# A change to a kernel

A Trainium2 kernel in Tile. Each change is traced through the code before it is run; then its result is given, and at the end why.

## The inputs

From the reference program:

~~~python
D_MODEL = 1024
BATCH = 1
SEQ = 1024
DEPTH = 2
GRID_W = 64
HEAD_DIM = 64
N_HEADS_TOTAL = D_MODEL // HEAD_DIM
GROUP_HEADS = N_HEADS_TOTAL // 4
GROUP_KV_HEADS = GROUP_HEADS // 2
GQA_GROUP = GROUP_HEADS // GROUP_KV_HEADS
MIX_WIDTH = 4 * GROUP_HEADS * HEAD_DIM
ROPE_THETA = 10000.0
NORM_EPS = 1e-6
Q_BLOCK = 128
NEG_INF = -1e30
NA_WIN_ROWS = 8
NA_WIN_COLS = 16
MLA_Q_RANK = D_MODEL // 4
MLA_KV_RANK = D_MODEL // 8
MLA_NOPE = HEAD_DIM
MLA_ROPE = HEAD_DIM // 2
MLA_V = HEAD_DIM
SW_WINDOW = 128
D_FF = 2816
CONV_W = 3
SPLIT_SIZES = (
    GROUP_HEADS * HEAD_DIM, GROUP_HEADS * HEAD_DIM, GROUP_HEADS * HEAD_DIM,
    MLA_Q_RANK, MLA_KV_RANK, MLA_ROPE,
    GROUP_HEADS * HEAD_DIM, GROUP_KV_HEADS * HEAD_DIM, GROUP_KV_HEADS * HEAD_DIM,
    GROUP_HEADS * HEAD_DIM, GROUP_KV_HEADS * HEAD_DIM, GROUP_KV_HEADS * HEAD_DIM,
)
IN_COLS = sum(SPLIT_SIZES)
kernel_name = 'hybrid_parallel_head_group_encoder'
_drawn_inputs = setup_inputs
def setup_inputs(seed: int = 0) -> dict:
    key = jax.random.key(seed)
    ks = jax.random.split(key, 20)
    f32 = jnp.float32
    def dense(k, shape, fan_in):
        return jax.random.normal(k, shape, f32) * fan_in ** -0.5
    def gain(k, n):
        return 1.0 + 0.05 * jax.random.normal(k, (DEPTH, n), f32)
    return {
        'x': jax.random.normal(ks[0], (BATCH, SEQ, D_MODEL), f32),
        'mix_pre_gain': gain(ks[1], D_MODEL),
        'w_in': dense(ks[2], (DEPTH, D_MODEL, IN_COLS), D_MODEL),
        'na_rpb': 0.1 * jax.random.normal(ks[3], (DEPTH, GROUP_HEADS, 2 * NA_WIN_ROWS - 1, 2 * NA_WIN_COLS - 1), f32),
        'mla_q_gain': gain(ks[4], MLA_Q_RANK),
        'mla_w_uq': dense(ks[5], (DEPTH, MLA_Q_RANK, GROUP_HEADS * (MLA_NOPE + MLA_ROPE)), MLA_Q_RANK),
        'mla_kv_gain': gain(ks[6], MLA_KV_RANK),
        'mla_w_ukv': dense(ks[7], (DEPTH, MLA_KV_RANK, GROUP_HEADS * (MLA_NOPE + MLA_V)), MLA_KV_RANK),
        'ax_q_gain': gain(ks[8], HEAD_DIM),
        'ax_k_gain': gain(ks[9], HEAD_DIM),
        'sw_sink': 0.5 * jax.random.normal(ks[10], (DEPTH, GROUP_HEADS), f32),
        'w_out': dense(ks[11], (DEPTH, MIX_WIDTH, D_MODEL), MIX_WIDTH),
        'mix_post_gain': gain(ks[12], D_MODEL),
        'ffn_pre_gain': gain(ks[13], D_MODEL),
        'w_up': dense(ks[14], (DEPTH, D_MODEL, 2 * D_FF), D_MODEL),
        'conv_w': dense(ks[15], (DEPTH, CONV_W, 2 * D_FF), CONV_W),
        'conv_b': 0.01 * jax.random.normal(ks[16], (DEPTH, 2 * D_FF), f32),
        'w_down': dense(ks[17], (DEPTH, D_FF, D_MODEL), D_FF),
        'ffn_post_gain': gain(ks[18], D_MODEL),
    }
def setup_inputs(seed=0):
    import zlib
    import numpy as np
    out = dict(_drawn_inputs(seed))
    spreads = {}
    factors = {'mla_q_gain': 3.096,
     'ax_q_gain': 4.402,
     'ax_k_gain': 4.307,
     'sw_sink': 8.0,
     'conv_b': 4.428}
    for name, (base, spread) in spreads.items():
        noise = np.random.default_rng([zlib.crc32(name.encode()), seed]).standard_normal(out[name].shape)
        drawn = base * np.exp(spread * noise) if base else spread * noise
        out[name] = jnp.asarray(drawn.astype(out[name].dtype))
    for name, factor in factors.items():
        out[name] = (out[name] * factor).astype(out[name].dtype)
    return out
~~~

## The kernel

This version passes the check below. Parts that the changes do not touch are left out, as marked.

~~~python
import math
from contextlib import ExitStack, nullcontext
import numpy as np
import concourse.bass as bass
import concourse.tile as tile
from concourse import mybir
from concourse._compat import with_exitstack
F32 = mybir.dt.float32
F32R = mybir.dt.float32r
AF = mybir.ActivationFunctionType
ALU = mybir.AluOpType
AX = mybir.AxisListType
PSUM = bass.MemoryType.PSUM
DRAM = bass.MemoryType.DRAM
D = 1024
S = 1024
NT = S // 128
NK = D // 128
DEPTH = 2
GRID_W = 64
D_FF = 2816
NFF = D_FF // 128
# ... lines 23 to 27 left out
C_Q = 1184
D_Q = 1696
P_A, P_B, P_BKR, P_C, P_D = 0, 6, 13, 14, 18
NPIECE = 22
def r32(ap):
    return ap.bitcast(F32)
P = dict(
# ... lines 35 to 45 left out
NP, NPT = 6, 5
class Kernel:
# ... lines 48 to 51 left out
    def rstd(self, out, mean, n=1):
        nc = self.nc
        nc.gpsimd.tensor_scalar(out=out, in0=mean, scalar1=EPS, scalar2=None, op0=ALU.add)
        return nc.gpsimd.tensor_tensor(out=out, in0=out, in1=self.mhalf.to_broadcast([128, n]), op=ALU.pow)
    def stat(self, n, name):
        return self.sm.tile([128, n], F32, tag=f"st{n}", name=name)
    def setup(self):
        nc, tc, ctx = self.nc, self.tc, self.ctx
        cp = self.cp = ctx.enter_context(tc.tile_pool(name="const", bufs=1))
        dr = self.dr = ctx.enter_context(tc.tile_pool(name="dram", bufs=1, space=DRAM))
        self.wp = ctx.enter_context(tc.tile_pool(name="wp", bufs=1))
        self.sm = ctx.enter_context(tc.tile_pool(name="small", bufs=8))
        self.big = ctx.enter_context(tc.tile_pool(name="big", bufs=1))
        self.banks = {}
        self.psp = ctx.enter_context(tc.tile_pool(name="ps", bufs=1, space=PSUM))
        self.mhalf = cp.tile([128, 1], F32, name="mhalf", tag="mhalf")
# ... lines 68 to 73 stand in the diff
        self.idr = cp.tile([128, 128], F32R, name="idr", tag="idr")
    def setup_gains(self, sp):
        nc = self.nc
        t = sp.tile([2 * DEPTH * NK, 128], F32, name="gct", tag="gct")
        for e, g in enumerate((self.mix_pre_gain, self.ffn_pre_gain)):
            nc.sync.dma_start(t[e * DEPTH * NK:(e + 1) * DEPTH * NK], g.rearrange("l (k p) -> (l k) p", p=128))
        nc.sync.dma_start(self.idf, self.c_ident)
        nc.vector.tensor_copy(self.idr, self.idf)
        n = 2 * DEPTH * NK
        ps = self.ps1([128, n], F32, "gcp")
        nc.tensor.transpose(ps, t, self.idf[:n, :n])
        nc.vector.tensor_copy(self.gcol.rearrange("p a l k -> p (a l k)"), ps)
    def setup_rest(self, sp):
# ... lines 87 to 90 left out
        self.rpb = self.dr.tile([nb + 128], F32, name="rpb", tag="rpb")
        zero = sp.tile([1, 64], F32, name="zero", tag="zero")
        nc.vector.memset(zero, 0.0)
        nc.sync.dma_start(self.rpb[0:64].unsqueeze(0), zero)
        nc.sync.dma_start(self.rpb[nb + 64:nb + 128].unsqueeze(0), zero)
        rt = sp.tile([DEPTH * 60, 2, 31], F32, name="rt", tag="rt")
        nc.sync.dma_start(rt[:, 0], self.na_rpb.rearrange("l h r c -> (l h r) c"))
        for nm, src in (("band", self.c_bandmask), ("colmask", self.c_colmask), ("rowmask", self.c_rowmask)):
            t = cp.tile(list(src.shape), F32, name=nm, tag=nm)
            nc.sync.dma_start(t, src)
            setattr(self, nm, t)
        self.cw = cp.tile([128, DEPTH, 4, 44], F32, name="cw", tag="cw")
        taps = []
        for l in range(DEPTH):
            for g in range(2):
                t = sp.tile([88, 128], F32, name="cwt", tag="cwt", bufs=2 * DEPTH)
                for e in range(2):
                    i = 2 * g + e
                    src = self.conv_w[l, i] if i < 3 else self.conv_b[l]
                    nc.sync.dma_start(t[44 * e:44 * e + 44], src.rearrange("(j p) -> j p", p=128))
# ... lines 111 to 120 left out
        return self.psp.tile(shape, dtype, tag="p1", name=name, bufs=2)
    def half(self, bank, whole=False):
        if bank not in self.banks:
            self.banks[bank] = dict(t=self.psp.tile([128, 512], F32, tag=bank, name=bank), n=0, last=None)
        b = self.banks[bank]
        if whole:
            return b["t"]
        b["n"] += 1
        return b["t"][:, b["n"] % 2 * 256:b["n"] % 2 * 256 + 256]
    def begin(self, bank):
        last = self.banks[bank]["last"] if bank else None
        return self.tc.issue_after(last.ins) if last else nullcontext()
    def through(self, bank, ins):
        if bank:
            self.banks[bank]["last"] = ins
    def ps2(self, name):
        return self.psp.tile([128, 1024], F32, tag="p2", name=name, bufs=2)
    def raw_weights(self, pieces, k0, kn, name):
        W = sum(p.shape[1] for p in pieces)
        raw = self.wp.tile([128, kn, W], F32, tag="raw", name=f"raw_{name}", bufs=2)
        c = 0
        for p in pieces:
            w = p.shape[1]
            self.nc.sync.dma_start(raw[:, :, c:c + w],
                                   p[k0 * 128:(k0 + kn) * 128, :].rearrange("(k p) c -> p k c", p=128))
            c += w
        return raw
    def split_weights(self, raw, name, pool=None, tag="whl", bufs=6, gain=None, into=None):
        nc, pool = self.nc, pool or self.wp
        if gain is not None and raw.shape[1] == NK:
            nc.gpsimd.tensor_tensor(out=raw, in0=raw, in1=gain.unsqueeze(2).to_broadcast(list(raw.shape)), op=ALU.mult)
            gain = None
        hi, lo = into or (pool.tile(list(raw.shape), F32R, tag=tag, name=f"w{e}_{name}", bufs=bufs) for e in ("hi", "lo"))
        if gain is None:
            nc.scalar.copy(hi, raw)
            nc.vector.tensor_tensor(out=lo, in0=raw, in1=r32(hi), op=ALU.subtract)
        else:
            for k in range(raw.shape[1]):
                nc.scalar.mul(hi[:, k, :], raw[:, k, :], gain[:, k:k + 1])
                nc.vector.scalar_tensor_tensor(out=lo[:, k, :], in0=raw[:, k, :], scalar=gain[:, k:k + 1],
                                               in1=r32(hi[:, k, :]), op0=ALU.mult, op1=ALU.subtract)
        return hi, lo
    def load_weights(self, pieces, k0, kn, name, *where, gain=None, into=None):
        if gain is not None:
            gain = gain[:, k0:k0 + kn]
        return self.split_weights(self.raw_weights(pieces, k0, kn, name), name, *where, gain=gain, into=into)
    def mm3(self, out, pairs, start=True, stop=True):
        nc = self.nc
        n = len(pairs)
        for i, ((ah, al), (bh, bl)) in enumerate(pairs):
            nc.tensor.matmul(out, ah, bh, start=start and i == 0, stop=False)
            nc.tensor.matmul(out, ah, bl, start=False, stop=False)
            last = nc.tensor.matmul(out, al, bh, start=False, stop=stop and i == n - 1)
        return last
    def bcast(self, pool, src, name, tag, bufs=1):
        n = src.shape[0]
        t = pool.tile([128, n], F32, tag=tag, name=name, bufs=bufs)
        self.nc.sync.dma_start(t, src.partition_broadcast(128))
        return t
    def transpose_split(self, src, hi, lo, n, tag):
        nc = self.nc
        for g in range(0, n, 4):
            m = min(4, n - g)
            pt = self.ps1([128, 4, 128], F32, f"pt_{tag}_{g}")
            for j in range(m):
                nc.tensor.transpose(pt[:, j, :], src[:, (g + j) * 128:(g + j + 1) * 128], self.idf)
            nc.scalar.copy(hi[:, g:g + m, :], pt[:, :m, :])
            nc.vector.tensor_tensor(out=lo[:, g:g + m, :], in0=pt[:, :m, :], in1=r32(hi[:, g:g + m, :]),
                                    op=ALU.subtract)
    def share(self, i, dtype, name, shape=(NK, 512)):
        return self.big.tile([128, *shape], dtype, tag=f"g{i}", name=name)
    def split_tiles(self, name):
        return [tuple(self.share(b + e, F32R, f"{name}_{b}{e}") for e in range(2)) for b in (2, 0)]
    @staticmethod
    def tok(h, t):
        return [x[:, :, (t % 4) * 128:(t % 4 + 1) * 128] for x in h[t // 4]]
    def row(self, ring, name):
        pool, tag, bufs = ring
        return pool.tile([128, D], F32, tag=tag, name=name, bufs=bufs)
    def square(self, junk, x, tag, y=None, gain=None, eng=None):
        nc = self.nc
        ms, rs = self.stat(1, f"ms_{tag}"), self.stat(1, f"rs_{tag}")
        nc.scalar.activation(junk, x, AF.Square, scale=1.0 / 32.0, accum_out=ms)
        with self.tc.issue_after(self.rstd(rs, ms).ins):
            if y is not None:
                (eng or nc.gpsimd).tensor_tensor(out=y, in0=y, in1=gain, op=ALU.mult)
        return rs
    def leave(self, xt, y, rs, dst, t):
        nc = self.nc
        nc.vector.scalar_tensor_tensor(out=xt, in0=y, scalar=rs, in1=xt, op0=ALU.mult, op1=ALU.add)
        nc.sync.dma_start(dst[t * 128:(t + 1) * 128, :], xt)
    def load_x(self, ring, src, t, name):
        xt = self.row(ring, name)
# ... lines 214 to 235 left out
    def table(self, pool, nm, n, name, tag="aux", bufs=4):
# ... lines 237 to 240 left out
    def first_proj(self, l, h):
# ... lines 242 to 250 left out
        with tc.tile_pool(name=f"lr{l}", bufs=1) as pool:
            self.ap = pool
            todo = [(i, t) for i in range(4) for t in range(NT)]
            late = []
            def window():
                i, t = todo.pop(0)
                f, nx = units[i], units[i + 1] if i < 3 else None
                bank = None if l and i == 0 and t % 3 else "ob"
# ... lines 259 to 291 left out
            for t, xt in enumerate(xts):
                xn = self.row((self.wp, "kq"[t % 2] + "s", 1), f"xn0_{t}")
                rs = self.square(xn, xt, f"h0_{t}")
# ... lines 295 to 321 left out
            def down(t):
                ps = self.ps1([128, 512], F32, f"b{l}_{t}") if t % 2 else self.half("pb", True)
                with self.begin(None if t % 2 else "pb"):
                    last = self.mm3(ps[:, :416], [([x[:, k, :] for x in self.tok(h, t)], ws[k]) for k in range(NK)])
                self.through(None if t % 2 else "pb", last)
                return ps
# ... lines 328 to 344 left out
            def up(t, c):
                ps = self.ps2(f"u{l}_{t}")
                self.mm3(ps[:, :384], [([x[:, k, :] for x in c], uq[k]) for k in range(2)])
                self.mm3(ps[:, 512:], [([x[:, 2, :] for x in c], ukv)])
                pv = ps[:, :384].rearrange("p (h c) -> p h c", c=96)
                st = pool.tile([128, 896], F32, tag="st", name=f"sb{l}_{t}", bufs=2)
                nc.scalar.mul(st[:, :256].rearrange("p (h c) -> p h c", c=64), pv[:, :, :64], B_SCALE)
                pe = pool.tile([128, 128], F32, tag="pe", name=f"pe{l}_{t}", bufs=2)
                nc.scalar.mul(pe.rearrange("p (h c) -> p h c", c=32), pv[:, :, 64:], B_SCALE)
                self.rope(pool, st[:, 256:384], pe, tab[:, :, t], 4, 1, 16, f"qpe{l}_{t}")
                nc.scalar.copy(st[:, 384:].rearrange("p (e h c) -> p e h c", e=2, c=64),
                               ps[:, 512:].rearrange("p (h e c) -> p e h c", e=2, c=64))
                self.store_z(t, P_B, st)
# ... lines 358 to 371 left out
    def proj_unit(self, l, h, kind, u):
# ... lines 373 to 380 left out
        ws = {}
        def raw(k):
            ws["raw", k] = self.raw_weights(pieces, k, 4, f"w{kind}{l}_{u}_{k}")
        def split(k):
            a, b = self.split_weights(ws["raw", k], f"w{kind}{l}_{u}_{k}", gain=self.gcol[:, 0, l, k:k + 4])
            for j in range(4):
                ws[k + j] = a[:, j, :], b[:, j, :]
        def part(ps, t, k, bank):
            with self.begin(bank if k == 0 else None):
                last = self.mm3(ps, [([x[:, k, :] for x in self.tok(h, t)], ws[k])], start=k == 0, stop=k == NK - 1)
            if k == NK - 1:
                self.through(bank, last)
        def store(t, ps):
# ... lines 394 to 401 left out
            else:
                z = pool.tile([128, 192], F32, tag="t", name=f"z{tag}", bufs=self.nt)
                c = pool.tile([128, 192], F32, tag="t", name=f"cn{tag}", bufs=self.nt)
                ms, rs = self.stat(3, f"cms{tag}"), self.stat(3, f"crs{tag}")
# ... lines 406 to 425 left out
        return dict(raw=raw, split=split, part=part, store=finish, rest=rest)
    def mix(self, l, h, x_src, x_dst):
        nc, tc = self.nc, self.tc
        with tc.tile_pool(name=f"mix{l}", bufs=1) as pool:
# ... lines 430 to 446 left out
            for i, (kind, u) in enumerate((("a", 0), ("a", 1), ("a", 2))):
# ... lines 448 to 453 left out
                for t in range(NT):
                    x = {}
                    def part(k, f=f, t=t, x=x, bank=None if i == 0 and t % 3 and t < 6 else "pb"):
                        if k == 0:
                            x["ps"] = self.half(bank) if bank else self.ps2(f"p{l}_{t}")[:, :256]
                        f["part"](x["ps"], t, k, bank)
# ... lines 460 to 463 left out
            def bias():
                self.bias = self.share(3, F32, f"bias{l}", (4, S))
            put(P["OD"] + P["OL0"] - .05, bias)
            for kind, s0, s1 in (("d", P["OD"], P["OC"]), ("c", P["OC"], P["OB"]), ("b", P["OB"], P["OE"])):
# ... lines 468 to 470 left out
                put(s0 + P["OR"], f["raw"])
                put(s0 + P["OS"], f["split"])
                todo = [(t, i) for t in range(NT) for i in range(2)]
                for x, (t, i) in enumerate(todo):
                    at = s0 + (s1 - s0) * x / len(todo)
                    put(at, lambda f=f, t=t, i=i: f["mm"](t, i))
                    put(at + P["OA"], lambda f=f, t=t, i=i: f["add"](t, i))
            t0 = 0.0
            for slot in range(-16, 4 * n):
                m = slot // 4
                kind = hs[max(m, 0)]["kind"]
                ln = P["L" + kind.upper()]
                for x, f in fill.get(slot, []):
                    self.at(t0 + x * ln, f)
                if slot >= 0:
                    self.gather(hs[m], slot % 4, t0, ln)
                for m in range(n):
                    d = int(hs[m]["kind"] in "da")
                    k = slot + 1 + d - 4 * m
                    if 0 <= k < 4:
                        self.score(hs[m], k, t0, ln)
                    k = slot + 5 + d - 4 * m
                    if 0 <= k < 4:
                        st = preps[m]
                        st = st[len(st) * k // 4:len(st) * (k + 1) // 4]
                        for j, f in enumerate(st):
                            for dt, ff in f:
                                self.at(t0 + ((P["PRA"] if hs[m]["kind"] == "a" else P["PR"]) + P["PRS"] * j / len(st)) * ln + dt, lambda ff=ff, hd=hs[m]: (ff(), hd.update(left=hd["left"] - 1)))
                for m in range(n):
                    if slot == 4 * m - dict(d=8, c=6, b=5, a=6)[hs[m]["kind"]]:
                        self.at(t0, hs[m]["load"])
                t0 += ln
            nh = self.tail(l, x_src, x_dst, t0)
            self.emit()
        return nh
    def tail(self, l, x_src, x_dst, t0):
        nc, pool = self.nc, self.ap
# ... lines 508 to 514 stand in the diff
            nc.sync.dma_start(self.post, self.mix_post_gain[l].partition_broadcast(128))
        self.at(t0 - 8.8 * ln, begin)
        for c in range(2):
            self.at(t0 - 4 * ln + 1, lambda c=c: f["load"](c))
        self.at(t0 - (64 - P["OE"]) * ln - 4, f["raw"])
        self.at(t0 - (64 - P["OE"]) * ln + 1.5, f["split"])
        self.at(t0 - 4 * ln + 1, gains)
        def tile(t, T):
            x = {}
            tag = f"{l}_{t}"
            def load():
                x["xt"] = self.load_x((self.wp, "z", 3), x_src, t, f"xo{tag}")
            def mm(i):
                f["mm"](t, i)
            def add(i):
                f["add"](t, i)
                x["y"] = self.y[t // 4][:, t % 4, :]
            def junk(name):
                return self.wp.tile([128, NT, 128], F32R, tag="qs", name=f"{name}{tag}", bufs=1).rearrange("p a b -> p (a b)")
            def ms1():
                x["rs"] = self.square(r32(junk("jk")), x["y"], f"p{tag}", x["y"], self.post, None if t == 5 else nc.vector)
            def xnew():
                self.leave(x["xt"], x["y"], x["rs"], x_dst, t)
                x["new"] = 1
            def ms2():
                assert x["new"] == 1
                x["new"] = 2
# ... lines 542 to 554 stand in the diff
                self.at(T + dt, g)
            return split
        T, Ts, splits = 0, [], []
        for t in range(NT):
            T = max(t0 - (3 - t // 2) * ln + P["T0"], T + P["TP"])
            Ts.append(T)
# ... lines 561 to 567 stand in the diff
        for _, _, f in sorted(self.events, key=lambda e: e[:2]):
            f()
    def out_group(self, l, kind):
        nc = self.nc
        ov = self.oT.rearrange("(g k p) s -> g p k s", p=128, k=2)
        g = "abcd".index(kind)
        tag = f"{kind}{l}"
        ws = {}
        def begin():
            assert all(self.ow.get((kind, i)) == 4 for i in range(2 if kind == "a" else 4))
            if kind == "d":
                self.y = [self.share(i, F32, f"y{l}_{i}", (4, S)) for i in range(2)]
            if kind == "a":
                ws["x"] = [[self.reg["K"][:, e, :] for e in range(2)], self.o1]
            else:
                if kind == "d":
                    self.o = self.share(2, F32R, f"o{l}", (2, 2, S))
                ws["x"] = [(self.o[:, k, 0], self.o[:, k, 1]) for k in range(2)]
        def load(c):
            if c == 0:
                begin()
            assert kind in "ad" or all(("bcd"["bcd".index(kind) + 1], "mm", 4 * c + t) in self.ow for t in range(4))
            cols = slice(c * 512, c * 512 + 512)
            for k, (hi, lo) in enumerate(ws["x"]):
                if kind == "a" and k == 1:
                    break
                raw = self.bias[:, 3, (c if kind == "a" else k) * 512:][:, :512]
                nc.sync.dma_start(raw, ov[g, :, k, cols])
                nc.vector.tensor_copy(hi[:, cols], raw)
                nc.gpsimd.tensor_tensor(out=lo[:, cols], in0=raw, in1=r32(hi[:, cols]), op=ALU.subtract)
        def raw():
            ws["raw"] = [self.raw_weights([self.w_out[l][:, i * 512:(i + 1) * 512]], 2 * g, 2, f"wo{tag}_{i}")
                         for i in range(2)]
        def split():
            ws["w"] = [self.split_weights(x, f"wo{tag}_{i}") for i, x in enumerate(ws["raw"])]
        def mm(t, i):
            self.ow[kind, "mm", t] = 1
            bank = None if i else "pb"
# ... lines 606 to 608 left out
            with self.begin(bank):
                last = self.mm3(ps, [([x[:, t * 128:(t + 1) * 128] for x in ws["x"][k]], [x[:, k, :] for x in ws["w"][i]])
                                     for k in range(2)])
            self.through(bank, last)
        def add(t, i):
            ps = ws["ps", t, i]
            y = self.y[t // 4][:, t % 4, i * 512:(i + 1) * 512]
            if kind == "d":
                nc.scalar.copy(y, ps)
            else:
                nc.vector.tensor_tensor(out=y, in0=y, in1=ps, op=ALU.add)
        return dict(load=load, raw=raw, split=split, mm=mm, add=add)
    def slot(self, kind, n):
        i = self.rot.get(kind, 0)
        self.rot[kind] = i + 1
        return self.reg[kind][:, i % n, :]
# ... lines 625 to 631 left out
    def prep(self, hd):
# ... lines 633 to 642 left out
        def load():
            for x in (pq, pk, pv) if new_kv else (pq,):
                self.zload(x)
            if kind == "b" and i == 0:
                assert self.zw[P_B + 2] == NT
                self.qpe = pool.tile([128, NT, 128], F32, tag="aux", name=f"qpe{tag}", bufs=4)
                nc.sync.dma_start(self.qpe, self.z[P_B + 2])
                self.kr = self.wp.tile([128, NT, 32], F32, tag="stage", name=f"kr{tag}", bufs=2)
                nc.sync.dma_start(self.kr, self.z[P_BKR, :, :, 0:32])
        hd["load"] = load
        def begin():
            s = hd["qs"] = self.wp.tile([128, NT, 128], F32R, tag="qs", name=f"qs{tag}", bufs=1)
            self.split_tok(s, self.pieces[pq][:, :, cq:cq + 64])
            hd["Q"] = self.slot("Q", 2)
            if new_kv:
                ks = hd["ks"] = self.wp.tile([128, NT, 128], F32R, tag="ks", name=f"ks{tag}", bufs=1)
                self.split_tok(ks, self.pieces[pk][:, :, ck:ck + 64])
                hd["K"] = [self.slot("K", 4) for _ in range(2)]
            else:
                hd["K"], hd["V"] = hd["prev"]["K"], hd["prev"]["V"]
                assert hd["prev"]["left"] == 0
                hd["vok"] = hd["prev"]["vok"]
            hd["ops"] = [(hd["Q"], hd["K"][0]), (hd["Q"], hd["K"][1])]
# ... lines 666 to 693 left out
        if new_kv:
            def val():
                V = hd["V"] = self.slot("V", 2).rearrange("p (t c) -> p t c", c=128)
# ... lines 697 to 706 left out
        hi, lo = order.index(0), order.index(1)
# ... lines 708 to 728 left out
        for half in range(2):
# ... lines 730 to 734 left out
        I = self.ap.tile([128, 10, 64], F32, tag="aux", name=f"bi{l}_{h}", bufs=4)
# ... lines 736 to 746 left out
    def score(self, hd, pair, t0, ln):
# ... lines 748 to 750 left out
        def tile(j, t):
# ... lines 752 to 802 left out
            def norm():
# ... lines 804 to 807 left out
                if kind == "d":
                    nc.vector.tensor_tensor(out=st["sum"], in0=st["sum"], in1=st["es"], op=ALU.add)
                    nc.vector.reciprocal(st["rr"], st["sum"])
                    if st["pd"][0].shape == x["p"].shape:
                        both = st["p"].rearrange("p (a b) -> p a b", b=512)[:, :, :n]
                        todo = [(both, st["rr"].unsqueeze(2).to_broadcast([128, 2, n]))]
                    else:
                        todo = [(p, st["rr"][:, e:e + 1].to_broadcast(list(p.shape))) for e, p in st["pd"].items()]
                else:
                    nc.vector.reciprocal(rr, st["sum"][:, j:j + 1])
                    todo = [(x["p"], rr.to_broadcast([128, n]))]
# ... lines 819 to 830 left out
    def gather(self, hd, pair, t0, ln):
# ... lines 832 to 843 left out
        both = [k for k in order if k in kts(q0) and k in kts(q0 + 1)]
# ... lines 845 to 848 left out
        rows, other = slice(0, 64), slice(64, 128)
        if late and hd["i"] == 3:
            rows, other = other, rows
        def chunk(i, t):
# ... lines 853 to 859 left out
                    nc.tensor.transpose(pt[:, j, :], st["P"][q, k], self.idf)
                x["sp"] = [pool.tile([128, 4, 128], F32R, tag="PT", name=f"PT{e}_{tag}_{i}", bufs=NPT) for e in "hl"]
            def hi():
                x["hi"] = 1
                nc.scalar.copy(x["sp"][0][:, :n], x["pt"][:, :n])
            def lo():
# ... lines 866 to 869 left out
            def pv(e):
# ... lines 871 to 875 left out
                while j < n:
# ... lines 877 to 881 left out
                    with self.begin("ob" if start else None):
                        last = nc.tensor.matmul(o[:, c:c + w * 128], hd["V"][:, k, :],
                                                x["sp"][e][:, j:j + w].rearrange("p a b -> p (a b)"),
                                                start=start, stop=stop)
                    if stop:
                        self.through("ob", last)
                    j += w
            self.at(t, tr)
            self.at(t + 0.11 * n + P["HI"], hi)
            self.at(t + 0.22 * n + P["LO"], lo)
# ... lines 892 to 897 left out
        def low():
            st["bot"] = pool.tile([128, 256], F32, tag="bot", name=f"bot_{tag}", bufs=2)
            nc.scalar.copy(st["bot"][rows], st["o"][other, :256])
        def end():
            bot, cols = st["bot"][rows], slice(pair * 256, pair * 256 + 256)
            nc.vector.tensor_tensor(out=bot, in0=st["o"][rows, :256], in1=bot, op=ALU.add)
            self.ow[kind, hd["i"]] = self.ow.get((kind, hd["i"]), 0) + 1
            self.ow[kind, hd["i"], pair] = 1
            if not late:
                nc.sync.dma_start(self.oT[head * 64:(head + 1) * 64, cols], bot)
                return
            hi, lo = (x[rows, cols] for x in self.o1)
            nc.scalar.copy(hi, bot)
# ... lines 911 to 942 stand in the diff
                else:
                    return nc.vector.tensor_tensor(out=y[t][:, cols], in0=y[t][:, cols], in1=ps, op=ALU.add)
            def product(ps, gs, ws, t, i, **flags):
                self.mm3(ps, [([x[:, t * 128:(t + 1) * 128] for x in g], [x[:, 0, i * 512:i * 512 + 512] for x in w])
# ... lines 947 to 975 stand in the diff
            def tile(t, T):
                x, tag = {}, f"f2{l}_{t}"
                fin = last and t == NT - 1
                def mm(k0, k1):
                    if k0 == 0:
                        if t % 3 < 2 and not fin:
                            ps = self.ps2(f"y{tag}")
                            x["ps"] = [ps[:, :512], ps[:, 512:]]
                            x["out"] = [(slice(0, D), ps)]
                        else:
                            x["ps"] = [self.ps1([128, 512], F32, f"y{tag}_{i}") for i in range(2)]
                            x["out"] = [(slice(i * 512, i * 512 + 512), x["ps"][i]) for i in range(2)]
                    for i in range(2):
                        product(x["ps"][i], pend[1][k0:k1], pend[2][k0:k1], t, i, start=k0 == 0, stop=k1 == 3)
                def adds():
                    for cols, ps in x["out"]:
                        added[t] = add(False, t, cols, ps)
                def junk():
                    return self.wp.tile([128, D], F32, tag="ks", name=f"jk{tag}")
                def leave():
                    x["xt"] = self.load_x((self.wp, "z", 3), x_src, t, f"xf{l}_{t}")
                    x["rs"] = self.square(junk(), y[t], f"p{tag}", y[t], gain)
                def half(i):
                    if i == 0:
                        x["xt"] = self.load_x((self.wp, "z", 3), x_src, t, f"xf{l}_{t}")
                        x["ms"], x["rs"] = self.stat(2, f"ms_{tag}"), self.stat(1, f"rs_{tag}")
                        x["yg"] = y[0]
                        x["jk"] = junk()
                    cols, ps = x["out"][i]
                    added[t] = add(False, t, cols, ps)
                    nc.scalar.activation(x["jk"][:, cols], y[t][:, cols], AF.Square, scale=1.0 / 32.0,
                                         accum_out=x["ms"][:, i:i + 1])
                    nc.vector.tensor_tensor(out=x["yg"][:, cols], in0=y[t][:, cols], in1=gain[:, cols], op=ALU.mult)
                def finish():
                    ms = x["ms"]
                    nc.gpsimd.tensor_tensor(out=ms[:, 0:1], in0=ms[:, 0:1], in1=ms[:, 1:2], op=ALU.add)
                    self.rstd(x["rs"], ms[:, 0:1])
                    for cols, _ in x["out"]:
                        xt = x["xt"][:, cols]
# ... lines 1015 to 1022 left out
                def xn():
                    nc.scalar.mul(y[t], x["xt"], x["rs"])
                def split():
                    self.transpose_split(y[t], *self.tok(nh, t), 8, tag)
# ... lines 1027 to 1041 left out
    def run(self):
# ... lines 1043 to 1045 left out
        src = self.x
        for l in range(self.depth):
# ... lines 1048 to 1051 left out
            dst = self.out if l == self.depth - 1 else self.xs[2 * l + 1]
            h = self.ffn(l, h, self.xs[2 * l], dst)
            src = dst
@with_exitstack
def encoder(ctx: ExitStack, tc: tile.TileContext, args, depth=DEPTH):
    Kernel(ctx, tc, dict(args, depth=depth)).run()
# ... lines 1058 to 1073 left out
    for nm, angs in (("mla", [_angles(t, 32)]), ("ax", [_angles(t // GRID_W, 32), _angles(t % GRID_W, 32)]),
                     ("full", [_angles(t, 64)])):
# ... lines 1076 to 1104 left out
~~~

## The check

Each version is built for the chip and then run in the instruction-level simulator with its race detector on. The run must end, and the outputs must be finite and agree with the reference within bounds. A version can fail by a data race, a semaphore race, a deadlock, NaN or inf, wrong values, a read of memory that it has not written, or a refusal by the build. The simulator fills memory that was never written with NaN and refuses most reads of bytes that still belong to an earlier tile. Tile gives a tile its slot at its first write; tiles of one tag take their slots in the order in which the code first writes them, while other ready work may be reordered; a deadlock over slots is found when the kernel is built.

## Change 1, to the kernel above

~~~diff
--- before.py
+++ after.py
@@ -68,6 +68,7 @@
         nc.vector.memset(self.mhalf, -0.5)
         self.z = dr.tile([NPIECE, 128, NT, 128], F32, name="z", tag="z")
         self.oT = dr.tile([D, S], F32, name="oT", tag="oT")
+        self.gate = dr.tile([NFF, 128, S], F32, name="gate", tag="gate")
         self.xs = [dr.tile([S, D], F32, name=f"xs{i}", tag=f"xs{i}") for i in range(2 * DEPTH - 1)]
         self.gcol = cp.tile([128, 2, DEPTH, NK], F32, name="gcol", tag="gcol")
         self.idf = cp.tile([128, 128], F32, name="idf", tag="idf")
@@ -508,7 +509,7 @@
         f = self.out_group(l, "a")
         def begin():
             self.o1 = [pool.tile([128, S], F32R, tag="aux", name=f"o1{e}{l}", bufs=4) for e in "hl"]
-        nh = [None, None]
+        ops, rows = {}, {}
         ln = P["LA"]
         def gains():
             self.post = pool.tile([128, D], F32, tag="aux", name=f"post{l}", bufs=4)
@@ -542,13 +543,18 @@
                 x["rs"] = self.square(r32(junk("jf")), x["xt"], f"f{tag}")
             def xn():
                 assert x["new"] == 2
-                x["xn"] = x["y"] if t < 4 else self.row((pool, "P", NP), f"xn{tag}")
-                nc.scalar.mul(x["xn"], x["xt"], x["rs"])
+                nc.scalar.mul(x["y"], x["xt"], x["rs"])
+                rows[t] = x["y"]
             def split():
-                b = t // 4
-                if nh[b] is None:
-                    nh[b] = tuple(self.share(2 - 2 * b + e, F32R, f"f{l}_{b}{e}") for e in range(2))
-                self.transpose_split(x["xn"], *self.tok(nh, t), 8, f"f{tag}")
+                if not ops:
+                    for nm, i in (("B11", 2), ("B21", 3)):
+                        w = self.share(i, F32R, f"f{nm}{l}", (2, 4, 512))
+                        ops[nm] = w[:, 0], w[:, 1]
+                    ops["B22"] = tuple(self.wp.tile([128, 4, 512], F32R, tag=f"r{i}", name=f"fB22{i}{l}") for i in "QV")
+                for nm, c in (("B11", 0), ("B21", 512)) if t % 2 == 0 else (("B22", 512),):
+                    self.operand(ops[nm], t // 2, rows[t][:, c:c + 512], f"f{nm}{tag}")
+                if t % 2:
+                    self.token_sums(rows[t - 1], rows[t])
             self.at(max(T - 8, Ts[t - 3] + 11) if t > 2 else T - 8, load)
             for dt, g in ((0, lambda: mm(0)), (0.8, lambda: add(0)), (0.9, lambda: mm(1)), (1.7, lambda: add(1)), (P["M1"], ms1),
                           (P["X1"], xnew), (P["M2"], ms2), (P["X2"], xn)):
@@ -561,7 +567,15 @@
             splits.append(tile(t, T))
         for t, g in enumerate(splits):
             self.at(max(Ts[t] + 12, t0 + P["TS"] + t * P["TT"]) if t < 4 else Ts[7] + P["TU"] + (t - 4) * P["TT"], g)
-        return nh
+        return ops, rows
+    def operand(self, dst, i, src, tag):
+        self.transpose_split(src, *(x[:, :, i * 128:(i + 1) * 128] for x in dst), 4, tag)
+    def token_sums(self, e, o):
+        nc = self.nc
+        e0, e1, o0, o1 = e[:, :512], e[:, 512:], o[:, :512], o[:, 512:]
+        for out, a, b, op in ((o1, o1, o0, ALU.subtract), (o0, o0, e0, ALU.subtract), (e0, o1, e0, ALU.add),
+                              (e1, e1, e0, ALU.subtract)):
+            nc.gpsimd.tensor_tensor(out=out, in0=a, in1=b, op=op)
     def at(self, t, f):
         self.events.append((t, len(self.events), f))
     def emit(self):
@@ -911,32 +925,145 @@
             nc.vector.tensor_tensor(out=lo, in0=bot, in1=r32(hi), op=ALU.subtract)
         self.at(tp + P["LOW"], low)
         self.at(tp + P["END"], end)
+    def gated(self, l, ops, rows):
+        nc, tc = self.nc, self.tc
+        with tc.tile_pool(name=f"fu{l}", bufs=1, reuse_waits="tile") as pool:
+            for nm in ("T1", "T2", "T4"):
+                w = pool.tile([128, 2, 4, 512], F32R, tag=nm, name=f"f{nm}{l}")
+                ops[nm] = w[:, 0], w[:, 1]
+            w = self.wp.tile([128, 2, 4, 512], F32R, tag="rK", name=f"fT3{l}")
+            ops["T3"] = w[:, 0], w[:, 1]
+            for i in range(4):
+                e, o = rows[2 * i], rows[2 * i + 1]
+                for nm, r, c in (("T2", e, 0), ("T1", o, 0), ("T3", o, 512), ("T4", e, 512)):
+                    self.operand(ops[nm], i, r[:, c:c + 512], f"f{nm}{l}_{i}")
+            more = self.share(0, F32R, f"more0{l}", (4, 1024)), self.share(1, F32R, f"more1{l}", (2, 1024))
+            slots = [None] * 6 + [more[0][:, i] for i in range(4)] + [more[1][:, i] for i in range(2)]
+            n = [0]
+            def slot(name):
+                x = slots[n[0] % len(slots)]
+                n[0] += 1
+                return self.wp.tile([128, D], F32R, tag="whl", name=name, bufs=6) if x is None else x
+            def weights(j):
+                g, v = (self.raw_weights([self.w_up[l][:, e * D_FF + j * 128:][:, :128]], 0, NK, f"wu{l}_{j}_{e}")
+                        for e in range(2))
+                for x in (g, v):
+                    nc.gpsimd.tensor_tensor(out=x, in0=x, in1=self.gcol[:, 1, l].unsqueeze(2).to_broadcast([128, NK, 128]),
+                                            op=ALU.mult)
+                q = self.wp.tile([128, NK, 128], F32, tag="qs", name=f"sums{l}_{j}")
+                def tt(out, a, b, op):
+                    nc.gpsimd.tensor_tensor(out=out, in0=a, in1=b, op=op)
+                def split(x, nm):
+                    k = x.shape[1]
+                    if k == NK:
+                        hi, lo = (slot(f"w{nm}{e}{l}_{j}").rearrange("p (k c) -> p k c", c=128) for e in "hl")
+                    else:
+                        both = slot(f"w{nm}{l}_{j}").rearrange("p (e k c) -> p e k c", e=2, c=128)
+                        hi, lo = both[:, 0], both[:, 1]
+                    nc.scalar.copy(hi, x)
+                    nc.vector.tensor_tensor(out=lo, in0=x, in1=r32(hi), op=ALU.subtract)
+                    return hi, lo
+                a11, a12, a21, a22 = g[:, :4], g[:, 4:], v[:, :4], v[:, 4:]
+                first = split(g, "g")
+                tt(q[:, :4], a11, a21, ALU.subtract)
+                tt(a21, a21, a22, ALU.add)
+                second = split(v, "v")
+                tt(q[:, 4:], a21, a11, ALU.subtract)
+                third = split(q, "q")
+                tt(a11, a12, q[:, 4:], ALU.subtract)
+                fourth = split(a11, "s")
+                def half(x, i):
+                    return x[0][:, 4 * i:4 * i + 4], x[1][:, 4 * i:4 * i + 4]
+                return dict(P1=(half(first, 0), "B11"), P2=(half(first, 1), "B21"), P3=(fourth, "B22"),
+                            P4=(half(second, 1), "T4"), P5=(half(second, 0), "T1"), P6=(half(third, 1), "T2"),
+                            P7=(half(third, 0), "T3"))
+            def tile(j):
+                ws = weights(j)
+                xy = self.ps2(f"u{l}_{j}")
+                x, y = xy[:, :512], xy[:, 512:]
+                bank = ("ob", "pb")[j % 2]
+                z = self.half(bank, True)
+                snap = {}
+                def product(ps, nm, start=True, stop=True):
+                    (ah, al), b = ws[nm]
+                    bh, bl = ops[b]
+                    w = 256 if j == 0 else 512
+                    last = None
+                    for c in range(0, 512, w):
+                        q = slice(c, c + w)
+                        with tc.issue_after(last.ins) if c else nullcontext():
+                            last = self.mm3(ps[:, q], [((ah[:, k], al[:, k]), (bh[:, k, q], bl[:, k, q])) for k in range(4)],
+                                            start=start and c == 0, stop=stop and c + w == 512)
+                    return last
+                def keep(nm, ps, i):
+                    tag, k = (("ks", 2), ("snap", 2))[i // 2]
+                    if i % 2 == 0:
+                        t = (self.wp if tag == "ks" else pool).tile([128, k, 512], F32, tag=tag, name=f"{nm}{l}_{j}")
+                        snap[tag] = t
+                    snap[nm] = snap[tag][:, i % 2]
+                    nc.scalar.copy(snap[nm], ps)
+                def part(u, o):
+                    return u.rearrange("p (i o w) -> p o i w", o=2, w=128)[:, o]
+                def four(ps):
+                    return ps.rearrange("p (i w) -> p i w", w=128)
+                def add(u, o, ps, b):
+                    nc.vector.tensor_tensor(out=part(u, o), in0=four(ps), in1=four(b), op=ALU.add)
+                def conv(u, e):
+                    c = self.row((self.wp, "z", 3), f"c{l}_{j}_{e}")
+                    ji = e * NFF + j
+                    w0, w1, w2, b = (self.cw[:, l, i, ji:ji + 1] for i in range(4))
+                    nc.scalar.activation(c, u, AF.Identity, bias=b, scale=w1)
+                    nc.vector.scalar_tensor_tensor(out=c[:, 1:], in0=u[:, :S - 1], scalar=w0, in1=c[:, 1:],
+                                                   op0=ALU.mult, op1=ALU.add)
+                    nc.vector.scalar_tensor_tensor(out=c[:, :S - 1], in0=u[:, 1:], scalar=w2, in1=c[:, :S - 1],
+                                                   op0=ALU.mult, op1=ALU.add)
+                    return c
+                def first():
+                    product(x, "P1", stop=False)
+                    keep("p1", x, 0)
+                    with self.begin(bank):
+                        last = product(z, "P2")
+                    self.through(bank, last)
+                    snap["ug"] = ug = self.row((self.wp, "z", 3), f"ug{l}_{j}")
+                    add(ug, 0, z, snap["p1"])
+                    product(y, "P3")
+                    keep("p3", y, 1)
+                def second():
+                    product(x, "P6", start=False, stop=False)
+                    keep("q", x, 2)
+                    product(y, "P5")
+                    nc.gpsimd.tensor_tensor(out=snap["p3"], in0=snap["p3"], in1=snap["q"], op=ALU.add)
+                    add(snap["ug"], 1, y, snap["p3"])
+                    product(x, "P7", start=False, stop=False)
+                    keep("r", x, 3)
+                    snap["cg"] = a = conv(snap["ug"], 0)
+                    nc.scalar.activation(a, a, AF.Gelu_apprx_tanh)
+                def third():
+                    product(x, "P4", start=False)
+                    uv = self.row((self.wp, "z", 3), f"uv{l}_{j}")
+                    add(uv, 1, y, snap["r"])
+                    nc.scalar.copy(part(uv, 0), four(x))
+                    c = conv(uv, 1)
+                    a = snap["cg"]
+                    nc.vector.tensor_tensor(out=a, in0=a, in1=c, op=ALU.mult)
+                    nc.sync.dma_start(self.gate[j], a)
+                return first, second, third
+            nx = tile(0)
+            nx[0]()
+            for j in range(NFF):
+                cur, nx = nx, tile(j + 1) if j + 1 < NFF else None
+                cur[1]()
+                if nx:
+                    nx[0]()
+                cur[2]()
     def ffn(self, l, h, x_src, x_dst):
         nc, tc = self.nc, self.tc
-        with tc.tile_pool(name=f"ff{l}", bufs=1) as pool:
+        self.gated(l, *h)
+        with tc.tile_pool(name=f"ff{l}", bufs=1, reuse_waits="tile") as pool:
             y = []
             for i, n in (("K", 4), ("Q", 2), ("V", 2)):
                 yt = self.wp.tile([128, n, D], F32, tag=f"r{i}", name=f"yf{i}{l}")
                 y += [yt[:, j, :] for j in range(n)]
-            def up(j, e):
-                c0 = e * D_FF + j * 128
-                w = self.load_weights([self.w_up[l][:, c0:c0 + 128]], 0, NK, f"wu{l}_{j}_{e}", gain=self.gcol[:, 1, l])
-                u = self.ps2(f"u{l}_{j}_{e}")
-                n, last = 256 if j == 0 else 512, None
-                for c in range(0, S, n):
-                    q = slice(c % 512, c % 512 + n)
-                    with tc.issue_after(last.ins) if c % 512 else nullcontext():
-                        last = self.mm3(u[:, c:c + n], [([x[:, k, :] for x in w], [x[:, k, q] for x in h[c // 512]])
-                                                        for k in range(NK)])
-                c = self.row((self.wp, "z", 3), f"c{l}_{j}_{e}")
-                ji = e * NFF + j
-                w0, w1, w2, b = (self.cw[:, l, i, ji:ji + 1] for i in range(4))
-                nc.scalar.activation(c, u, AF.Identity, bias=b, scale=w1)
-                nc.vector.scalar_tensor_tensor(out=c[:, 1:], in0=u[:, :S - 1], scalar=w0, in1=c[:, 1:],
-                                               op0=ALU.mult, op1=ALU.add)
-                nc.vector.scalar_tensor_tensor(out=c[:, :S - 1], in0=u[:, 1:], scalar=w2, in1=c[:, :S - 1],
-                                               op0=ALU.mult, op1=ALU.add)
-                return c
             def add(first, t, cols, ps):
                 if first:
                     nc.scalar.copy(y[t][:, cols], ps)
@@ -947,29 +1074,34 @@
                               for g, w in zip(gs, ws)], **flags)
             def down(j0, gs, ws):
                 for t in range(NT):
+                    if t % 3 < 2:
+                        ps = self.ps2(f"y{l}_{j0}_{t}")
+                        for i in range(2):
+                            product(ps[:, i * 512:i * 512 + 512], gs, ws, t, i)
+                        add(j0 == 0, t, slice(0, D), ps)
+                        continue
                     for i in range(2):
                         ps = self.ps1([128, 512], F32, f"y{l}_{j0}_{t}_{i}")
                         product(ps, gs, ws, t, i)
                         add(j0 == 0, t, slice(i * 512, i * 512 + 512), ps)
+            def load(j):
+                where = (self.wp, "whl", 6) if j < 1 else (pool, "wd", 6)
+                w = self.load_weights([self.w_down[l]], j, 1, f"wd{l}_{j}", *where)
+                raw = self.wp.tile([128, S], F32, tag="z", name=f"graw{l}_{j}", bufs=3)
+                nc.sync.dma_start(raw, self.gate[j])
+                g = self.split_weights(raw, f"g{l}_{j}", *(where if j < 1 else (pool, "g", 6)))
+                return g, w
             last = l == self.depth - 1
-            pend = None
-            j = 0
+            groups, j = [], 0
             for n in [1] + 9 * [2] + [3]:
-                j0, gs, ws = j, [], []
-                for j in range(j0, j0 + n):
-                    a, v = up(j, 0), up(j, 1)
-                    if pend:
-                        down(*pend)
-                        pend = None
-                    nc.scalar.activation(a, a, AF.Gelu_apprx_tanh)
-                    nc.vector.tensor_tensor(out=a, in0=a, in1=v, op=ALU.mult)
-                    gh, gl = (pool.tile([128, S], F32R, tag="g", name=f"g{l}_{j}_{e}", bufs=6) for e in range(2))
-                    nc.scalar.copy(gh, a)
-                    nc.vector.tensor_tensor(out=gl, in0=a, in1=r32(gh), op=ALU.subtract)
-                    gs.append((gh, gl))
-                    ws.append(self.load_weights([self.w_down[l]], j, 1, f"wd{l}_{j}", pool, "wd", 6))
-                j += 1
-                pend = (j0, gs, ws)
+                groups.append((j, n))
+                j += n
+            todo = []
+            for j0, n in groups:
+                todo.append((j0, *zip(*[load(j) for j in range(j0, j0 + n)])))
+                if len(todo) > 1:
+                    down(*todo.pop(0))
+            pend, = todo
             gain = self.bcast(self.wp, self.ffn_post_gain[l], f"g_ff{l}", "qs")
             nh = None if last else self.split_tiles(f"h{l + 1}")
             self.events, added = [], {}
~~~

### Trace

1. The diff, hunk by hunk.
   - Setup: a DRAM tile `gate` [22,128,1024].
   - `tail`: `nh` becomes `ops, rows`. `xn` scales into `x["y"]`. `split` fills B11 (share 2), B21 (share 3) and B22 (tags `rQ`, `rV`).
   - `operand` and `token_sums`: transposes of 4 blocks, and four in-place GpSimd sums.
   - `gated`: new pool `fu`. T1, T2, T4 live there, T3 on tag `rK`. A ring of 12 weight slots (6 of `whl`, 6 in shares 0 and 1). PSUM: `p2` and the banks `ob`/`pb`. Tags `qs`, `ks`, `snap`, `raw`, and `z` with `bufs` 3.
   - `ffn`: calls `gated`, then runs `down` from `gate` reloaded through tag `z`, in groups of 1, 9×2 and 3.

2. Token algebra, with e0=B11, e1=B21, o0=B12, o1=B22. `token_sums` gives o1=B22−B12=T3, o0=B12−B11=T1, e0=T3+B11=T2, e1=B21−T2=−T4. Each read sees the value it needs, because `e0` is rewritten only after `o0` has used it. `split` transposes B11, B21 and B22 before the sums. `gated` then takes T2 from (e,0), T1 from (o,0), T3 from (o,512) and −T4 from (e,512), which matches the slices.

3. Weight algebra. `q[:, :4]`=A11−A21, `a21`=A21+A22, `q[:, 4:]`=S1−A11, and `a11`=A12−S2 comes after `first = split(g)`. Products: x holds P1, then P1+P6 (kept as `q`), then +P7 (kept as `r`), then plus A22·(−T4), which is C21. y holds P3 (kept), then P5. `p3+q+P5` is C12 and `P5+r` is C22. z+p1 is C11. The values come out right.

4. Does the long accumulation in x survive? At j=0, w is 256, and `start=start and c==0` sets the flag only on the first half. The Trainium skill's PSUM page says that `first_mm` clears the bits over the whole 2 KiB bank and that a matmul without it overwrites where the bit is clear. So columns 256–511 are overwritten by their first matmul, and the first half's bits are not cleared again; `tc.issue_after(last.ins)` holds the order. P6, P7 and P4 use `start=False` and add. y is the other bank of the pair, so `start` on P3 and P5 does not touch x. The partial read by `keep` is a synchronised read, which that page says the hardware allows.

5. PSUM slots. `xy` comes from `p2` with 2 buffers: tile 0 and tile 1 hold both, and tile 2 is made after `cur[2]()` of tile 0 has been emitted. z alternates `ob` and `pb`. No cycle arises here.

6. Weight ring, 7 slots per j out of 12. Tile 0 takes 0–6. Tile 1 takes 7–11, then 0 and 1, which are tile 0's g hi and lo; their readers P1 and P2 sit in `nx[0]()`, already emitted. Tile 2 takes 2–8: 2–6 are tile 0's v, q and s, and 7, 8 are tile 1's g, all with readers emitted. Tile 3 takes 9, 10, 11, 0, 1, 2, 3: tile 1's remaining slots and tile 2's g. This ring never waits on a later instruction.

7. `ks` and `snap`, one buffer each. `ks` of j holds p1 and p3, last read in `second` of j; the next `ks` is written in `first` of j+1, emitted afterwards. `snap` of j holds q and r, with r last read in `third` of j, before `second` of j+1. Both fit. `qs` holds one `q`, whose readers are all inside `weights`.

8. Tag `z`, `bufs` 3. Do all rows live at one time fit? Each tile makes four rows: `ug` in `first`, `cg` (the `c` of `conv(snap["ug"], 0)`) in `second`, `uv` and the value `c` in `third`. The loop emits
   `cur[1]()`, `nx[0]()`, `cur[2]()`.
   First writes therefore run: ug0, cg0, ug1, uv0, cv0, cg1, ug2, uv1, cv1.
   - ug0 takes a slot, and cg0 a second. ug0 is released after the taps of `conv` read it.
   - ug1 takes the third slot, written by `add(ug, 0, z, snap["p1"])` of tile 1.
   - uv0 takes the slot that ug0 gave back. The holders are now cg0, ug1 and uv0.
   - cv0 needs a slot for `nc.scalar.activation(c, u, AF.Identity, ...)`.

9. Can any of the three holders be released before cv0 is written?
   - cg0 is read by `nc.vector.tensor_tensor(out=a, in0=a, in1=c, op=ALU.mult)` and then by the DMA to `self.gate[j]`. Both follow cv0.
   - uv0 is the input `u` of the very instruction that writes cv0.
   - ug1 still needs `add(snap["ug"], 1, ...)` and `conv(snap["ug"], 0)` in `second` of tile 1. That conv writes cg1, another `z` row, whose first write stands after cv0 in the code.

   Thus cv0 waits on cg0, uv0 or ug1, and each waits on cv0. Four rows must be live in three slots.

10. Could reordering of ready work break the cycle? Rows of one tag are first written in code order, so cg1 cannot go ahead of cv0, and ug1 cannot go after it. `reuse_waits="tile"` is given to the pools `fu` and `ff`, while `z` belongs to `self.wp`, created as `tile_pool(name="wp", bufs=1)`; the buffer count comes from the `3` in `self.row((self.wp, "z", 3), ...)`. The removed `up` read `u` straight from PSUM and kept only two `c` rows per j, which three slots could hold. At the last trip `nx` is None, so no ug stands between and three would do, but the cycle has closed at j=0.

11. Remaining places. `operand` goes through `ps1` and writes SBUF on ScalarE and VectorE, and the GpSimd operands are all in SBUF. `rQ` and `rV` take [128,4,512], 8 KiB, matching their later [128,2,1024] use; T3 on `rK` is 16 KiB, as is the later [128,4,1024]. In `ffn`, `zip(*[load(j) ...])` gives `(j0, gs, ws)`; the first group uses four `whl` tiles, and two later groups need at most 2·2+2·3=10 hi/lo pieces per tag against 6, so the last group must wait on the previous `down`. For the last pair, `todo` loads 3 pairs (6 tiles) before `down` of the group before is emitted, whose 4 tiles are still held. That would leave 2 free slots for 6 tiles, yet those waits are only on `down` instructions emitted later on other engines' queues; whether they close a cycle depends on `raw` and on queue order. Either way it comes later than step 9.

12. Weighing: the algebra and the weight ring hold. The `z` cycle at j=0 holds on every schedule, and is found when slots are assigned at build, before any value is computed. Forecast: the build reports a deadlock over tag `z`, with the value row of tile 0 waiting while cg0, ug1 and uv0 hold the three slots.

Verdict before the run: it deadlocks (chance of passing: 4 in 100).

### Result

The version deadlocked.

~~~text
DeadlockException: Deadlock detected!
Tile c0_0_1_9234 (needed by I-9235, InstActivation from kernel.py::1015) is waiting for a slot of tag 'z' of pool 'wp' (bufs=3); all of that tag's slots are held by c0_0_0_9161, ug0_1_9192, uv0_0_9231.
Tile u0_3_9395 (needed by I-9442, InstMatmult from kernel.py::172) is waiting for a slot of tag 'p2' of pool 'ps' (bufs=2); all of that tag's slots are held by u0_1_9083, u0_2_9263.
Tile q0_2_9408 (needed by I-9409, InstTensorCopy from kernel.py::1004) is waiting for a slot of tag 'snap' of pool 'fu0' (bufs=1); all of that tag's slots are held by q0_1_9276.
Tile wgh0_4_9511 (needed by I-9513, InstTensorCopy from kernel.py::963) is waiting for a slot of tag 'whl' of pool 'wp' (bufs=6); all of that tag's slots are held by wqh0_3_9387, wql0_3_9388, ws0_3_9392, wvh0_2_9253, wvl0_2_9254, wvl0_3_9383.
Tile raw_wu0_5_0_9634 (needed by I-9635, InstDMACopy from kernel.py::145) is waiting for a slot of tag 'raw' of pool 'wp' (bufs=2); all of that tag's slots are held by raw_wu0_4_0_9504, raw_wu0_4_1_9506.
If the tiles on a line above must be live at the same time, raise bufs= for their tag or give some of them another tag.
  line 1233, in kernel: with tile.TileContext(nc, pool_alloc_mode="queue") as tc:
~~~

## Why change 1 failed

Another version passed the same check. Against the failing version (the hunks that bear on the fault; 3 others are left out):

~~~diff
--- before.py
+++ after.py
@@ -1019,22 +1019,23 @@
                                                    op0=ALU.mult, op1=ALU.add)
                     return c
                 def first():
-                    product(x, "P1", stop=False)
+                    product(x, "P1")
                     keep("p1", x, 0)
                     with self.begin(bank):
                         last = product(z, "P2")
                     self.through(bank, last)
+                def gate():
                     snap["ug"] = ug = self.row((self.wp, "z", 3), f"ug{l}_{j}")
                     add(ug, 0, z, snap["p1"])
                     product(y, "P3")
                     keep("p3", y, 1)
                 def second():
-                    product(x, "P6", start=False, stop=False)
+                    product(x, "P6", start=False)
                     keep("q", x, 2)
                     product(y, "P5")
                     nc.gpsimd.tensor_tensor(out=snap["p3"], in0=snap["p3"], in1=snap["q"], op=ALU.add)
                     add(snap["ug"], 1, y, snap["p3"])
-                    product(x, "P7", start=False, stop=False)
+                    product(x, "P7", start=False)
                     keep("r", x, 3)
                     snap["cg"] = a = conv(snap["ug"], 0)
                     nc.scalar.activation(a, a, AF.Gelu_apprx_tanh)
@@ -1047,15 +1048,16 @@
                     a = snap["cg"]
                     nc.vector.tensor_tensor(out=a, in0=a, in1=c, op=ALU.mult)
                     nc.sync.dma_start(self.gate[j], a)
-                return first, second, third
+                return first, gate, second, third
             nx = tile(0)
             nx[0]()
             for j in range(NFF):
                 cur, nx = nx, tile(j + 1) if j + 1 < NFF else None
                 cur[1]()
+                cur[2]()
                 if nx:
                     nx[0]()
-                cur[2]()
+                cur[3]()
     def ffn(self, l, h, x_src, x_dst):
         nc, tc = self.nc, self.tc
         self.gated(l, *h)
~~~

The tag `z` has three slots. With the loop order `cur[1]()`, `nx[0]()`, `cur[2]()`, the first writes to it run ug0, cg0, ug1, uv0, cv0. ug0 frees its slot once `conv(snap["ug"], 0)` has read it, and uv0 takes that slot.

When `conv(uv, 1)` must write cv0, the message shows the slots held by c0_0_0 (cg0), ug0_1 and uv0_0. cg0 is last read by the multiply with cv0 and by the store to `self.gate[j]`. uv0 is the input of the waiting activation. ug0_1 is released only after its own conv, which writes cg1, a later row of the same tag. The rule that rows of one tag are first written in code order closes the cycle: four rows are live in three slots.

The waits on `p2`, `snap`, `whl` and `raw` are likely queued behind this one.

The repair moves `snap["ug"] = ug = self.row(...)` into `gate`, and the loop calls `gate` and `second` of a tile only after `cur[3]()` of the tile before. The order becomes cg0, uv0, cv0, ug1, so at most three rows are live. That cures the cycle. The `stop=False` dropped in the same hunk has no bearing on `z`.

On a chip. The build stops while the instructions are being ordered, so no program exists and nothing reaches a chip.

The trace in hindsight. Steps 8 and 9 decided it: they listed the first writes up to cv0 and showed that cg0, ug1 and uv0 each wait on cv0. The message names exactly those three holders. Four rows per tile, seven ring slots of twelve, and three rows on the last trip all recount the same.

Step 11 left open whether the `down` groups, 4 + 6 = 10 tiles against 6, close a second cycle. It rested partly on queue order. The hunks given here leave those lines alone and the version passes, so, unless one of the three hunks left out changes them, the doubt settles as no deadlock.

To carry over. When a software-pipelined loop lets the next stage take a row of a shared tag early, list the first writes in code order over two trips and count the rows live at each one. If the early row's release needs a later row of the same tag, it cannot free a slot for the row in between.
